# A change to a kernel

A Trainium2 kernel in Tile. Each change is traced through the code before it is run; then its result is given, and at the end why.

## The inputs

From the reference program:

~~~python
D_MODEL = 1024
BATCH = 1
SEQ = 1024
DEPTH = 1
GM_WIDTH = D_MODEL
GM_GROUPS = 8
GM_GROUP_DIM = GM_WIDTH // GM_GROUPS
GM_CHUNK = 128
SSM_D_INNER = 2 * D_MODEL
SSM_HEAD_DIM = 64
SSM_HEADS = SSM_D_INNER // SSM_HEAD_DIM
SSM_GROUPS = 8
SSM_HEADS_PER_GROUP = SSM_HEADS // SSM_GROUPS
SSM_STATE = 128
SSM_CONV = 4
SSM_CHUNK = 128
SSM_CONV_DIM = SSM_D_INNER + 2 * SSM_GROUPS * SSM_STATE
N_BRANCH = 2
SPLITS = (
    GM_WIDTH,
    2 * GM_WIDTH,
    3 * GM_WIDTH,
    3 * GM_WIDTH + SSM_D_INNER,
    3 * GM_WIDTH + SSM_D_INNER + SSM_CONV_DIM,
    3 * GM_WIDTH + SSM_D_INNER + SSM_CONV_DIM + SSM_HEADS,
    3 * GM_WIDTH + SSM_D_INNER + SSM_CONV_DIM + SSM_HEADS + D_MODEL,
)
N_IN = 3 * GM_WIDTH + SSM_D_INNER + SSM_CONV_DIM + SSM_HEADS + N_BRANCH * D_MODEL
EPS = 1e-6
kernel_name = "hybrid_gmlp_ssd_gated_merge"
_drawn_inputs = setup_inputs
def setup_inputs(seed: int = 0) -> dict:
    key = jax.random.key(seed)
    ks = jax.random.split(key, 24)
    nrm = jax.random.normal
    L, D = DEPTH, D_MODEL
    dt0 = jnp.exp(jax.random.uniform(ks[10], (L, SSM_HEADS), minval=np.log(1e-3), maxval=np.log(1e-1)))
    return {
        "x": nrm(ks[0], (BATCH, SEQ, D), jnp.float32),
        "c": nrm(ks[1], (BATCH, D), jnp.float32),
        "ada_w": nrm(ks[2], (L, D, 3 * D), jnp.float32) * D ** -0.5,
        "ada_b": 0.01 * nrm(ks[3], (L, 3 * D), jnp.float32),
        "norm_w": 1.0 + 0.1 * nrm(ks[4], (L, D), jnp.float32),
        "w_in": nrm(ks[5], (L, D, N_IN), jnp.float32) * D ** -0.5,
        "gm_ln_w": 1.0 + 0.1 * nrm(ks[6], (L, GM_WIDTH), jnp.float32),
        "gm_ln_b": 0.01 * nrm(ks[7], (L, GM_WIDTH), jnp.float32),
        "gm_ws": nrm(ks[8], (L, GM_GROUPS, GM_CHUNK, GM_CHUNK), jnp.float32) * GM_CHUNK ** -0.5,
        "gm_bs": 1.0 + 0.1 * nrm(ks[9], (L, GM_GROUPS, GM_CHUNK), jnp.float32),
        "conv_w": nrm(ks[11], (L, SSM_CONV, SSM_CONV_DIM), jnp.float32) * SSM_CONV ** -0.5,
        "conv_b": 0.01 * nrm(ks[12], (L, SSM_CONV_DIM), jnp.float32),
        "dt_bias": dt0 + jnp.log(-jnp.expm1(-dt0)),
        "a_log": jnp.log(jax.random.uniform(ks[13], (L, SSM_HEADS), minval=1.0, maxval=16.0)),
        "d_skip": 1.0 + 0.1 * nrm(ks[14], (L, SSM_HEADS), jnp.float32),
        "ssm_norm_w": 1.0 + 0.1 * nrm(ks[15], (L, SSM_D_INNER), jnp.float32),
        "w_proj_a": nrm(ks[16], (L, GM_WIDTH, D), jnp.float32) * GM_WIDTH ** -0.5,
        "w_proj_b": nrm(ks[17], (L, SSM_D_INNER, D), jnp.float32) * SSM_D_INNER ** -0.5,
        "w_out": nrm(ks[18], (L, D, D), jnp.float32) * D ** -0.5,
        "final_norm_w": 1.0 + 0.1 * nrm(ks[19], (D,), jnp.float32),
    }
def setup_inputs(seed=0):
    import zlib
    import numpy as np
    out = dict(_drawn_inputs(seed))
    spreads = {}
    factors = {'ada_b': 5.493,
     'gm_ln_w': 3.422,
     'gm_ln_b': 39.527,
     'conv_b': 24.003,
     'd_skip': 20.294,
     'gm_bs': 2.72}
    for name, (base, spread) in spreads.items():
        noise = np.random.default_rng([zlib.crc32(name.encode()), seed]).standard_normal(out[name].shape)
        drawn = base * np.exp(spread * noise) if base else spread * noise
        out[name] = __import__('jax').numpy.asarray(drawn.astype(out[name].dtype))
    for name, factor in factors.items():
        out[name] = (out[name] * factor).astype(out[name].dtype)
    return out
~~~

## The kernel

This version passes the check below. Parts that the changes do not touch are left out, as marked.

~~~python
from contextlib import ExitStack
import concourse.bass as bass
import concourse.tile as tile
from concourse import mybir
from concourse._compat import with_exitstack
from concourse.masks import make_identity
F32 = mybir.dt.float32
F32R = mybir.dt.float32r
I32 = mybir.dt.int32
AF = mybir.ActivationFunctionType
ALU = mybir.AluOpType
PSUM = bass.MemoryType.PSUM
DRAM = bass.MemoryType.DRAM
P = 128
D = 1024
S = 1024
KT = D // P
# ... lines 18 to 20 left out
NH = 32
HD = 64
EPS = 1e-6
COL_U, COL_V, COL_ZG = 0, 1024, 2048
COL_Z = 3072
COL_XBC = 5120
COL_DT = 9216
COL_GA, COL_GB = 9248, 10272
# ... lines 29 to 35 left out
):
    nc = tc.nc
    V, A, G, PE = nc.vector, nc.scalar, nc.gpsimd, nc.tensor
    ctx.enter_context(nc.allow_non_contiguous_dma(reason="small parameter vectors"))
    x, out = x[0], out[0]
    ada_w, w_in, gm_ws, gm_bs = ada_w[0], w_in[0], gm_ws[0], gm_bs[0]
# ... lines 42 to 53 left out
    th_d = dt_([2 * D, S], "th_d")
    dt_d = dt_([P, 512], "dt_d")
# ... lines 56 to 63 left out
    pin = tc.keep_in_program_order
    def mm(acc, l, r, first=True, last=True):
        pin(PE.matmul(acc, l, r, start=first, stop=last))
    def tp(dst, src, idn):
        pin(PE.transpose(dst, src, idn))
    def f32(t):
        return t.bitcast(F32)
    def load(dst, src):
        pin(nc.sync.dma_start(dst, src))
    def store(dst, src):
        nc.scalar.dma_start(dst, src)
# ... lines 75 to 79 left out
    G.affine_select(out=tri, in_=ones, compare_op=ALU.is_ge, fill=0.0, base=0,
                    pattern=[[1, P]], channel_multiplier=-1)
# ... lines 82 to 86 left out
        for _ in range(3):
# ... lines 88 to 90 left out
    par = cst([P, P], "par")
# ... lines 92 to 100 left out
    nacs = cst([P, NCH * NH], "nacs")
    cd = cst([P, NCH * NH], "cd")
# ... lines 103 to 105 left out
    snw = par2[:, 32:48]
    lnw = par2[:, 48:56]
    lnb = par2[:, 56:64]
# ... lines 109 to 155 stand in the diff
        V.memset(scz, 0.0)
        def load_pk():
            at = 0
            for src, n in [(c, 8), (norm_w, 8), (ada_b, 24)]:
# ... lines 160 to 195 stand in the diff
        warm(11)
        tp(pp[:, 0:P], pk, ident)
        pin(V.tensor_copy(par, pp[:, 0:P]))
        pin(V.tensor_scalar_add(par[:, 24:32], par[:, 24:32], 1.0))
        pin(A.activation(sc, par[:, 0:8], AF.Tanh, scale=0.5))
        pin(V.scalar_tensor_tensor(sc, sc, 1.0, par[:, 0:8], op0=ALU.add, op1=ALU.mult))
# ... lines 202 to 212 stand in the diff
        def modulation_product(n):
            pm, row = pms[n], mds[n]
# ... lines 215 to 280 stand in the diff
            pin(G.tensor_tensor(rs[:, bs], sq0[:, bs], nhalf[:, bs], op=ALU.pow))
        def normed(t, half, eng):
            part = xt[t][:, half * 512 : (half + 1) * 512]
# ... lines 284 to 298 stand in the diff
        matvec(0)
        warm(3)
        modulation_product(0)
        modulation(0)
        square(2)
        factors(0, 3)
# ... lines 305 to 400 stand in the diff
    wsp = wspool.__enter__()
    gmpool = tc.tile_pool(name="gmpool", bufs=1, side="right", reuse_waits="tile")
# ... lines 403 to 413 stand in the diff
        load(dsk, d_skip.to_broadcast([P, NH]))
        pkb = wide("pkb").rearrange("p (i q) -> p i q", q=P)
        G.memset(pkb[:, 0], 0.0)
        at = 0
        for src, n in [(conv_b, 32), (ssm_norm_w, 16), (gm_ln_w, 8), (gm_ln_b, 8)]:
            load(pkb[at : at + n, 0], src[0].rearrange("(r q) -> r q", q=P))
            at += n
        load(pkb[:, 1], conv_w[0].rearrange("k (i q) -> (k i) q", q=P))
        later(4, small_parameters2, pkb)
    def small_parameters2(pkb):
        pp = bank("pp1")
        for i in range(2):
            tp(pp[:, i * P : (i + 1) * P], pkb[:, i], ident)
        for i in range(2):
            V.tensor_copy((par2, cwt)[i], pp[:, i * P : (i + 1) * P])
# ... lines 429 to 454 stand in the diff
        a = {}
        for nm, col, k0 in (("11", c1, 0), ("21", c2, 0), ("22", c2, 4), ("12", c1, 4)):
            a[nm] = t = wt(f"a{nm}{name}", "ws", 8, F32)
            load(t.rearrange("p (k c) -> p k c", k=4),
                 w_in[k0 * P : (k0 + 4) * P, col : col + P].rearrange("(k p) c -> p k c", p=P))
        s1, s2, s4 = (wt(f"s{i}{name}", "ws", 8, F32) for i in (1, 2, 4))
        s3 = a["21"]
        parts = {"p1": a["11"], "p5": s1, "p6": s2, "p3": s4, "p2": a["12"], "p7": s3, "p4": a["22"]}
# ... lines 463 to 474 left out
        parts_of("p1", "p5", "p6", "p3", "p2", "p7", "p4")
        return ops
    def product(ps, l, bn, first=True):
        (lh, ll), (rh, rl) = l, bop[bn]
        for n, (lw, r) in enumerate(((lh, rh), (lh, rl), (ll, rh))):
            for k in range(4):
# ... lines 481 to 487 stand in the diff
        def out(f, *a):
            with tc.high_priority():
                keep(f(*a))
        def p2():
            pz = bank(f"z{name}")
            product(pz, ops["p2"], "b21")
            out(V.tensor_add, c1[:, 0:512], c1[:, 0:512], pz)
        px = psum.tile([P, 512], F32, name=f"x{name}", tag="px", bufs=2)
# ... lines 496 to 499 left out
        py = bank(f"y{name}")
        product(py, ops["p5"], "t1")
        c2 = wide(f"c2{name}") if p2r else None
        p5 = c2[:, 512:1024] if p2r else gm.tile([P, 512], F32, name=f"p5{name}", tag="p5")
# ... lines 504 to 528 left out
        def p4():
# ... lines 530 to 542 left out
    def dt_part1():
        dtt = wide("dtt2")
# ... lines 545 to 563 left out
        A.activation(e, e, AF.Exp, scale=-1.0)
# ... lines 565 to 582 left out
        V.scalar_tensor_tensor(pl, pl, 1.0, e, op0=ALU.add, op1=ALU.mult)
        V.tensor_scalar(dtr, dtr, 0.0, 0.5, op0=ALU.max, op1=ALU.mult)
# ... lines 585 to 616 left out
        G.affine_select(out=wsn, in_=wsn, compare_op=ALU.is_ge, fill=0.0, base=0,
                        pattern=[[0, NG], [-1, P]], channel_multiplier=1)
# ... lines 619 to 629 left out
        hi, lo, one = wide(f"{name}h", F32R), wide(f"{name}l", F32R), wide(f"{name}1", F32R)[:, 0:P]
# ... lines 631 to 674 left out
    def gated_weights(gb, i):
        j, q = divmod(i, 2)
        raw = wide(f"wog{i}")
# ... lines 678 to 706 left out
    def wb_parts(i, name, at, n, t):
        hl = pre.tile([P, n, 2, 2 * P], F32R, name=f"{name}{at}_{i}", tag=name)
# ... lines 709 to 717 left out
    def wb_sums(i):
        raw = wbr.pop(i)
        a11, a12, a22, a21 = (raw[:, n] for n in range(4))
        V.tensor_add(a22, a22, a21)
        V.tensor_sub(a21, a11, a21)
        V.tensor_sub(a11, a22, a11)
        V.tensor_sub(a12, a12, a11)
# ... lines 725 to 782 stand in the diff
        def part(nm, j):
            return res[nm][j // 2][:, j % 2 * 512 : (j % 2 + 1) * 512]
        def finished(nm, i):
# ... lines 786 to 792 left out
        def emptied(nm):
            with tc.high_priority():
                for j in range(4):
                    b = ps["x" if nm in ("p1", "p6", "p7", "p4") else "y"][j]
                    if nm in ("p1", "p5", "p6", "p4"):
                        to = {"p1": "c11", "p5": "c22", "p6": "c12", "p4": "c21"}[nm]
                        if j == 0:
                            result(to)
                        A.copy(part(to, j), b)
                    else:
                        to = {"p3": "c12", "p7": "c22", "p2": "c11"}[nm]
                        V.tensor_add(part(to, j), part(to, j), b)
# ... lines 805 to 835 stand in the diff
                    ps["y"] = [bank(f"vz{j}") for j in range(4)]
            run_tasks()
    def v_stats():
        for ch in range(NCH):
            V.bn_aggr(mv[:, ch, :], bst[:, ch])
        V.tensor_scalar_add(vr[:, 0, :], mv[:, :, 1], EPS)
        rsqrt(vr[:, 1, :], vr[:, 0, :], vr[:, 2, :])
        V.scalar_tensor_tensor(vr[:, 2, :], mv[:, :, 0], -1.0, vr[:, 1, :], op0=ALU.mult, op1=ALU.mult)
# ... lines 844 to 850 left out
    def mix(g):
# ... lines 852 to 854 left out
        for q in range(2):
            pm = bank(f"mix{g}_{q}")
# ... lines 857 to 898 left out
    convs = []
    for g in range(NG):
        convs.append((f"cb{g}", COL_XBC + (24 + g) * P, COL_XBC + (16 + g) * P,
                      conv_done(24 + g, g, 0), conv_done(16 + g, g, 1), None))
        convs.append((f"x{g}", COL_XBC + 2 * g * P, COL_XBC + (2 * g + 1) * P,
                      conv_done(2 * g, g, 2), conv_done(2 * g + 1, g, 3), None))
    light = []
# ... lines 906 to 922 stand in the diff
    nstep = [0]
    work, last, posts = [], {}, []
    def link(key, f):
# ... lines 926 to 938 left out
    class Group:
# ... lines 940 to 965 left out
        def decay(self, s):
            dcy, sub = self.pre[s][1], fac(nacs, self.g, s)
            for i in range(2):
                for h in range(HPG):
                    link("A", lambda: A.activation(dcy[:, h, i, :], dcy[:, h, i, :], AF.Exp,
                                                   bias=sub[:, i, h : h + 1]))
        def prep(self, s):
            g, nm = self.g, f"{self.g}_{s}"
            sl, dcy, ea = self.pre[s]
            px, pc = bank(f"px{nm}"), bank(f"pc{nm}")
# ... lines 976 to 984 left out
            link("V", lambda: V.tensor_tensor(d3, d3, pc[:, 0:256].unsqueeze(1).to_broadcast([P, HPG, 256]), op=ALU.mult))
            for v, f in (("xd", dthq), ("xe", dde)):
                t = p2x.tile([P, 512], F32, name=f"{v}{nm}", tag=v, bufs=3)
                link("V", lambda: V.tensor_tensor(t.rearrange("p (i h w) -> p i h w", i=2, h=HPG), x4,
                                    fac(f, g, s).unsqueeze(3).to_broadcast([P, 2, HPG, HD]), op=ALU.mult))
                xs.append(t)
            bn = p2x.tile([P, 256], F32, name=f"bn{nm}", tag="bn", bufs=3)
# ... lines 992 to 1015 left out
                link("V", lambda: V.scalar_tensor_tensor(y1[:, j], sl[:, 2 + j], dskt[:, 2 * g + j : 2 * g + j + 1],
                                           yi[:, j * 256 : (j + 1) * 256], op0=ALU.mult, op1=ALU.add))
# ... lines 1018 to 1025 left out
                link("G", lambda: G.tensor_mul(v3(self.next), v3(self.st),
                                 fac(cd, self.g, s)[:, i].unsqueeze(2).to_broadcast([P, HPG, HD])))
# ... lines 1028 to 1030 left out
                link("V", lambda: V.tensor_copy(self.next, sp[:, 0:256]))
            else:
                link("V", lambda: V.tensor_add(self.next, self.next, sp[:, i * 256 : (i + 1) * 256]))
# ... lines 1034 to 1050 left out
                self.yz[s // 2] = p2r.tile([P, 2, 512], F32, name=f"yz{nm}", tag="w4", bufs=4)
# ... lines 1052 to 1054 left out
            link("V", lambda: V.tensor_tensor(m[:, :, t0:], yn.rearrange("p (j l) -> p j l", j=2)[:, :, t0:], ea[:, :, t0:],
                                op=ALU.mult))
            link("G", lambda: G.tensor_add(y1[:, :, t0:], y1[:, :, t0:], m[:, :, t0:]))
            link("G", lambda: G.tensor_mul(yz, y1, sl[:, 4:6]))
# ... lines 1059 to 1073 left out
            link("G", lambda: G.tensor_add(self.late[0], self.late[0], self.late[1]))
        def squares(self, q, sq):
            for j in range(2):
                link("A", lambda: A.activation(sq[j], sq[j], AF.Square))
            work.append((slot[0] + 3, self.sum, q, sq))
        def sum(self, q, sq):
            link("G", lambda: G.tensor_add(sq[0], sq[0], sq[1]))
            later(2, posts.append, (self, q, sq[:1]))
        def post2(self, q, sq):
# ... lines 1083 to 1087 left out
            keep = pin if late else lambda i: i
# ... lines 1089 to 1132 left out
            later(4 + 5 * n, decays, n + 1)
            g, s = order[n]
            later(13 + n, groups[g].prep, s)
# ... lines 1136 to 1146 stand in the diff
        return hp.tile([P, 512], dt, name=name, tag=tag or room.pop(0))
    def ring(n):
        return [room.pop(0) for _ in range(n)], [0]
    def turn(r, name, dt=F32R):
        tags, at = r
        at[0] += 1
        return take(name, tags[(at[0] - 1) % len(tags)], dt)
# ... lines 1154 to 1173 left out
    def wa_block(dd):
        was[dd] = []
        for i, wr in enumerate(war.pop(dd)):
            wh, wl = turn(wah_r[0], f"wah{dd}_{i}"), turn(wal_r[0], f"wal{dd}_{i}")
# ... lines 1178 to 1180 left out
        for i, (wh, wl, wr) in enumerate(was[dd]):
# ... lines 1182 to 1201 left out
            for k in range(2, 6):
                ya_operand(k)
    todo = jobs + tail
# ... lines 1205 to 1216 stand in the diff
        if n == 0:
            later(5, stats)
        if n == NPRE:
            gxpool.__exit__(None, None, None)
            prepool = tc.tile_pool(name="prepool", bufs=1, side="right", reuse_waits="tile")
            pre = prepool.__enter__()
# ... lines 1223 to 1227 left out
        if n == len(jobs):
# ... lines 1229 to 1233 left out
            p2rpool = tc.tile_pool(name="p2r", bufs=1, side="right", reuse_waits="tile")
            p2r = p2rpool.__enter__()
# ... lines 1236 to 1239 left out
        if n + 2 == len(todo):
            wspool.__exit__(None, None, None)
            p2xpool = tc.tile_pool(name="p2x", bufs=1, side="right", reuse_waits="tile")
# ... lines 1243 to 1254 left out
    p2qpool = tc.tile_pool(name="p2q", bufs=1, side="right", reuse_waits="tile")
    p2q = p2qpool.__enter__()
    def proj_a():
        for dd in range(KT):
            if dd + 2 < KT:
                wa_load(dd + 2)
            ths, pms = [], []
# ... lines 1262 to 1266 left out
            for k in range(KT):
                wh, wl = was[dd][k // 4]
# ... lines 1269 to 1278 left out
            keep = pin if dd == KT - 1 else lambda i: i
# ... lines 1280 to 1306 left out
        for _ in range(n):
# ... lines 1308 to 1389 left out
    units = [(nm, k) for nm in ("p1", "p3", "p6", "p5", "p7", "p2", "p4") for k in range(KT)]
    aops, bops, raws = {}, {}, {}
    fresh = {"p1": (0, 0), "p3": (KT, 1), "p6": (0, 1), "p2": (KT, 0)}
    def loads(u):
        nm, k = units[u]
        if nm in fresh:
# ... lines 1396 to 1398 left out
        if nm in WB:
            load(f32(t), wb_d[k][:, WB[nm]])
        else:
            raws[u] = raw = gate_slot(f"{nm}r{k}") if nm == "p1" else slot_tile(f"{nm}r{k}")
            n = k if nm == "p1" else KT + k
            load(raw, w_proj_b[n * P : (n + 1) * P, 0:512])
    def operands(u):
        nm, k = units[u]
        if nm in fresh:
            n, h = fresh[nm]
            y_norm(n + k, h)
        b11, b12 = yt[k, 0], yt.get((k, 1))
        b21, b22 = yt.get((KT + k, 0)), yt.get((KT + k, 1))
        t = {"p1": b11, "p2": b21, "p5": b12, "p3": b22, "p6": b22, "p7": b11, "p4": b21}[nm]
        if nm == "p6":
            V.tensor_sub(b22, b22, b12)
        elif nm == "p5":
            V.tensor_sub(b12, b12, b11)
        elif nm == "p7":
            V.tensor_sub(b11, b22, b11)
        hi, lo = turn(bh_r, f"{nm}bh{k}"), turn(bl_r, f"{nm}bl{k}")
        keep = pin if u < 4 else lambda i: i
        keep(A.copy(hi, t))
        keep(V.tensor_sub(lo, t, f32(hi)))
        bops[u] = hi, lo
        if nm == "p3":
            V.tensor_add(b22, b22, b11)
        if nm not in WB:
            a, raw = aops[u], raws.pop(u)
            keep(A.copy(a[:, 0], raw))
            keep(V.tensor_sub(a[:, 1], raw, f32(a[:, 0])))
        if nm == "p5":
            give(f"yn{k}_1")
        elif nm == "p7":
            give(f"yn{k}_0")
        elif nm == "p2":
            give(f"p2r{k}")
            V.tensor_sub(b21, b21, b22)
            give(f"yn{KT + k}_1")
        elif nm == "p4":
            give(f"yn{KT + k}_0")
    def multiply(u, ps):
        nm, k = units[u]
        first = nm in ("p1", "p5", "p2", "p3")
        a, (bh, bl) = aops.pop(u), bops.pop(u)
# ... lines 1444 to 1469 left out
    raw, opa, opb, freed = {}, {}, {}, {}
    def split(nm, j, last=True):
        t, name = raw.pop((nm, j)) if last else raw[nm, j]
        hi, lo = place(f"{nm}h{j}"), place(f"{nm}l{j}")
        A.copy(hi[0], t)
        i = V.tensor_sub(lo[0], t, f32(hi[0]))
        opa[nm, j], freed[nm, j] = (hi[0], lo[0]), [hi, lo]
        if last and name:
            give(name)
        return i
# ... lines 1480 to 1482 left out
        acc = psx[j] if c is None else c
        V.scalar_tensor_tensor(dst, th, 1.0, acc, op0=ALU.add, op1=ALU.mult)
        V.tensor_add(dst, dst, ma)
        nm = (("a11", "a21"), ("a12", "a22"))[b // 4][h]
        raw[nm, j] = dst, name
# ... lines 1488 to 1507 left out
        hi, t = place(f"wh{nm}{j}"), wor.pop((nm, j))
# ... lines 1509 to 1515 left out
    LEAD, LOAD = 4, 6
# ... lines 1517 to 1532 left out
    for tags, _ in (wah_r[0], wal_r[0], tha_r):
        room.extend(tags)
    ps1.__exit__(None, None, None)
    ps3 = tc.tile_pool(name="ps3", bufs=1, space=PSUM, reuse_waits="tile")
    psb = ps3.__enter__()
    psx = psy = None
    sums, more = {}, []
# ... lines 1540 to 1542 left out
    for u, (nm, k) in enumerate(units):
# ... lines 1544 to 1569 left out
        if nm in ("p7", "p2", "p4") and k % 2 == (nm != "p4"):
# ... lines 1571 to 1579 left out
                        V.tensor_add(sums["p3", j], sums["p3", j], psx[j])
                    elif nm == "p5":
                        V.tensor_add(sums["p3", j], sums["p3", j], sums["p5", j])
                        more.append((j, 1, sums["p3", j], f"p3_{j}"))
                    elif nm == "p7":
                        V.tensor_add(sums["p5", j], sums["p5", j], psx[j])
                        more.append((4 + j, 1, sums["p5", j], f"p5_{j}"))
                    elif nm == "p2":
                        V.tensor_add(sums["p1", j], sums["p1", j], psy[j])
# ... lines 1589 to 1592 left out
    part = dthq[:, 0:16]
# ... lines 1594 to 1599 left out
        for _ in range(3):
# ... lines 1601 to 1606 left out
        (ah, al), (bh, bl) = opa[nm, j], [p[0] for p in opb[bn, j]]
# ... lines 1608 to 1643 left out
    acc = {"x": banks("ox", "y"), "y": banks("oy", "x")}
    junk = gate_slot("junk")
    for nm, bn, pn, first, t0, c, done in PRODUCTS:
        ps = acc[pn]
# ... lines 1648 to 1691 left out
    lo, hi = slice(0, 256), slice(256, 512)
    ps, r = acc["y"], rows[3]
# ... lines 1694 to 1729 left out
def kernel(**inputs):
# ... lines 1731 to 1737 left out
    for name in _INS:
        a = _np.ascontiguousarray(inputs[name])
        arrays[f"in_{name}_dram"] = a
        args.append(nc.dram_tensor(f"in_{name}_dram", a.shape, _mybir.dt.from_np(a.dtype), kind="ExternalInput").ap())
    for i, (shape, dtype) in enumerate(_OUTS):
        dt = _mybir.dt.from_np(_np.dtype(dtype))
        args.append(nc.dram_tensor(f"out_{i}_dram", shape, dt, kind="ExternalOutput").ap())
# ... lines 1745 to 1749 left out
~~~

## The check

Each version is built for the chip and then run in the instruction-level simulator with its race detector on. The run must end, and the outputs must be finite and agree with the reference within bounds. A version can fail by a data race, a semaphore race, a deadlock, NaN or inf, wrong values, a read of memory that it has not written, or a refusal by the build. The simulator fills memory that was never written with NaN and refuses most reads of bytes that still belong to an earlier tile. Tile gives a tile its slot at its first write; tiles of one tag take their slots in the order in which the code first writes them, while other ready work may be reordered; a deadlock over slots is found when the kernel is built.

## Change 1, to the kernel above

~~~diff
--- before.py
+++ after.py
@@ -109,47 +109,84 @@
     hpool = tc.tile_pool(name="hpool", bufs=1, reuse_waits="tile")
     hp = hpool.__enter__()
     BN = ("b11", "t1", "t2", "b22", "t3", "b21", "t4")
-    bop = {}
-    for nm in BN:
-        bop[nm] = [[hp.tile([P, 512], F32R, name=f"{nm}{v}{k}", tag=f"{nm}{v}{k}") for k in range(4)] for v in "hl"]
-    KS = (0, 4, 1, 5, 2, 6, 3, 7)
-    W0 = 256
-    NB0 = 2
-    ps0 = tc.tile_pool(name="ps0", bufs=1, space=PSUM)
-    psum0 = ps0.__enter__()
-    def ax(name, tag="pm"):
-        return psum0.tile([P, 512], F32, name=name, tag=tag, bufs=2 if tag == "px" else 1)
+    bop = {nm: [[None] * 4, [None] * 4] for nm in BN}
+    def opnd(nm, v, k):
+        if bop[nm][v][k] is None:
+            tag = f"{nm}{'hl'[v]}{k}"
+            bop[nm][v][k] = hp.tile([P, 512], F32R, name=tag, tag=tag)
+        return bop[nm][v][k]
+    ps1 = tc.tile_pool(name="ps1", bufs=1, space=PSUM, reuse_waits="tile")
+    psum = ps1.__enter__()
+    pending, pairs_done = [], []
+    def bank(name):
+        if pairs_done:
+            pairs_done.append(name)
+            if len(pairs_done) % 4 == 2:
+                return psum.tile([P, 512], F32, name=name, tag="px", bufs=2)
+        return psum.tile([P, 512], F32, name=name, tag="bk", bufs=6)
+    tasks = []
+    slot = [0]
+    def later(delay, f, *a):
+        tasks.append((slot[0] + delay, f, a))
+    def run_tasks():
+        slot[0] += 1
+        due = [t for t in tasks if t[0] <= slot[0]]
+        for t in due:
+            tasks.remove(t)
+            t[1](*t[2])
     hfs = {}
-    def last_split(nm):
-        hi, lo, t = bop[nm][0][3], bop[nm][1][3], hfs[{"t1": (3, 0), "t2": (7, 1), "t3": (3, 1), "t4": (7, 0)}[nm]]
-        pin(A.copy(hi, t))
-        pin(V.tensor_sub(lo, t, f32(hi)))
-    def last_sum(i):
-        b11, b12, b21, b22 = (hfs[3 + 4 * (j // 2), j % 2] for j in range(4))
-        pin(V.tensor_sub(*((b11, b12, b11), (b12, b22, b12), (b22, b22, b11), (b21, b21, b22))[i]))
     w4pool = tc.tile_pool(name="w4pool", bufs=1, side="right", reuse_waits="tile")
     w4p = w4pool.__enter__()
     w4 = [w4p, 6]
     def wide(name, dt=F32):
         return w4[0].tile([P, S], dt, name=name, tag="w4", bufs=w4[1])
+    def split(nm, k, t):
+        hi, lo = opnd(nm, 0, k), opnd(nm, 1, k)
+        pin(A.copy(hi, t))
+        pin(V.tensor_sub(lo, t, f32(hi)))
+    def t1_part(k):
+        pin(V.tensor_sub(hfs[k, 0], hfs[k, 1], hfs[k, 0]))
+        split("t1", k, hfs[k, 0])
+    def t3_part(k):
+        pin(G.tensor_sub(hfs[k, 1], hfs[k + 4, 1], hfs[k, 1]))
+        split("t3", k, hfs[k, 1])
+    def b22_part(k):
+        split("b22", k, hfs[k + 4, 1])
+    def t2_part(k):
+        pin(G.tensor_sub(hfs[k + 4, 1], hfs[k + 4, 1], hfs[k, 0]))
+        split("t2", k, hfs[k + 4, 1])
+    def b21_part(k):
+        split("b21", k, hfs[k + 4, 0])
+    def t4_part(k):
+        pin(G.tensor_sub(hfs[k + 4, 0], hfs[k + 4, 0], hfs[k + 4, 1]))
+        split("t4", k, hfs[k + 4, 0])
+    V_OPS = (("p1", "b11", "x"), ("p5", "t1", "y"), ("p6", "t2", "x"), ("p3", "b22", "y"), ("p7", "t3", "x"),
+             ("p2", "b21", "y"), ("p4", "t4", "x"))
+    v_units = [(nm, k) for nm, _, _ in V_OPS for k in range(4)]
+    wops = {}
+    vps = {"x": [psum.tile([P, 512], F32, name=f"vx{j}", tag="px", bufs=2) for j in range(2)]}
+    vps["x"] += [bank(f"vx{j}") for j in (2, 3)]
+    def v_unit(u):
+        nm, k = v_units[u]
+        _, bn, pn = V_OPS[u // 4]
+        (bh, bl), (wh, wl) = (bop[bn][v][k] for v in range(2)), wops.pop(u)
+        for j in range(4):
+            for n, (l, r) in enumerate(((bh, wh), (bl, wh), (bh, wl))):
+                pin(PE.matmul(vps[pn][j], l[:, j * P : (j + 1) * P], r, start=nm in ("p1", "p5", "p2") and n + k == 0,
+                              stop=n == 2 and k == 3, skip_group_check=nm not in ("p1", "p5", "p2")))
+                yield
     with tc.tile_pool(name="p0", bufs=1, reuse_waits="tile") as p0:
-        pxs = {(0, 0): ax("px0_0", "px")}
-        pp = ax("pp")
-        pd = ax("pd", "pd")
-        accw = [psum0.tile([P, 1024], F32, name=f"acc{i}", tag=f"acc{i}") for i in range(NB0)]
-        accs = [[t[:, 0:512], t[:, 512:1024]] for t in accw]
+        pp = bank("pp")
+        pd = bank("pd")
         xt = [p0.tile([P, D], F32, name=f"x{t}", tag=f"x{t}") for t in range(NCH)]
-        aw, wk = {}, {}
-        pms, mds, hhs = {}, {}, {}
-        def aw_tile(n):
-            return p0.tile([P, KT, 2, P], F32, name=f"aw{n}", tag="aw", bufs=2)
+        aw, pms, mds, pxs, raws = {}, {}, {}, {}, {}
+        AW = (("b21", 0), ("b21", 1), ("b22", 0), ("b22", 1), ("t2", 0), ("t2", 1), ("b21", 0), ("b21", 1))
         hf2 = {}
         def hf_tile(k, h):
             if k not in hf2:
                 hf2[k] = wide(f"hf{k}")
             return hf2[k][:, h * 512 : (h + 1) * 512]
-        aw[0] = aw_tile(0)
-        hfs[0, 0] = hf_tile(0, 0)
+        junk, junk2 = wide("junk"), wide("junk2")
         pk = p0.tile([P, P], F32, name="pk", tag="pk")
         V.memset(pk, 0.0)
         scz = p0.tile([P, KT, 32], F32, name="scz", tag="scz")
@@ -160,36 +197,47 @@
                 load(pk[at : at + n, :], src[0].rearrange("(r q) -> r q", q=P))
                 at += n
         def load_aw(n):
-            k = KS[n]
-            if n:
-                aw[n] = aw_tile(n)
-            for j in range(2):
-                load(aw[n][:, :, j, :],
-                     ada_w[:, j * D + k * P : j * D + (k + 1) * P].rearrange("(k p) c -> p k c", p=P))
-        def load_w0(n):
-            k = KS[n]
-            raw = p0.tile([P, W0], F32, name=f"w0r{n}", tag="w0r", bufs=2)
-            hi = p0.tile([P, W0], F32R, name=f"w0h{n}", tag="w0h", bufs=2)
-            lo = p0.tile([P, W0], F32R, name=f"w0l{n}", tag="w0l", bufs=2)
-            load(raw, w_in[k * P : (k + 1) * P, COL_GA : COL_GA + W0])
-            wk[n] = (raw, hi, lo)
-        def split_w0(n):
-            raw, hi, lo = wk[n]
-            pin(A.copy(hi, raw))
-            pin(V.tensor_sub(lo, raw, f32(hi)))
+            nm, v = AW[n]
+            aw[n] = [hp.tile([P, 4, P], F32, name=f"aw{n}_{i}", tag=f"{nm}{'hl'[v]}{i}") for i in range(4)]
+            for i in range(2):
+                for j in range(2):
+                    load(aw[n][2 * i + j], ada_w[i * 512 : (i + 1) * 512, j * D + n * P : j * D + (n + 1) * P]
+                         .rearrange("(k p) c -> p k c", p=P))
         def load_x(ts):
             for t in ts:
                 load(xt[t], x[t * P : (t + 1) * P, :])
+        def load_v(u):
+            nm, k = v_units[u]
+            raws[u] = []
+            for r, c in {"p1": ((0, 0),), "p5": ((0, 1), (4, 1))}[nm]:
+                w = p0.tile([P, 512], F32, name=f"av{u}_{r}", tag="av", bufs=8)
+                load(w, w_in[(r + k) * P : (r + k + 1) * P, COL_V + c * 512 : COL_V + (c + 1) * 512])
+                raws[u].append(w)
+        def v_operand(u):
+            nm, k = v_units[u]
+            q = raws.pop(u)
+            t = q[-1]
+            if nm == "p5":
+                pin(V.tensor_add(t, q[0], t))
+            hi, lo = (hp.tile([P, 512], F32R, name=f"{nm}{v}{k}", tag=f"t4{v}{k}") for v in "hl")
+            pin(A.copy(hi, t))
+            pin(V.tensor_sub(lo, t, f32(hi)))
+            wops[u] = hi, lo
+        wd = p0.tile([P, KT, NH], F32, name="wd", tag="wd")
         load_aw(0)
         load_pk()
         load_x(range(4))
-        load_w0(0)
+        load_v(0)
+        load_aw(1)
+        load_v(1)
+        load_aw(2)
         load_x(range(4, NCH))
-        load_aw(1)
-        load_w0(1)
-        wd = p0.tile([P, KT, NH], F32, name="wd", tag="wd")
-        def late_loads():
-            load(wd, w_in[:, COL_DT : COL_DT + NH].rearrange("(k p) c -> p k c", p=P))
+        load_v(2)
+        load_aw(3)
+        load_v(3)
+        load(wd, w_in[:, COL_DT : COL_DT + NH].rearrange("(k p) c -> p k c", p=P))
+        load_aw(4)
+        load_aw(5)
         def warm(n):
             for _ in range(n):
                 mm(pd[:, 0:P], ident, ones)
@@ -202,11 +250,13 @@
         pin(V.tensor_scalar_mul(sc, sc, 0.5))
         pin(V.tensor_copy(scz[:, :, 0:1], sc.unsqueeze(2)))
         def matvec(n):
-            pms[n] = pm = ax(f"pm{n}")
+            pms[n] = pm = bank(f"pm{n}")
             for i in range(KT):
                 q = i % 4
-                mm(pm[32 * q : 32 * q + 32, 0:256], scz[:, i, :], aw[n][:, i].rearrange("p j c -> p (j c)"),
-                   i < 4, i >= 4)
+                for j in range(2):
+                    pin(PE.matmul(pm[32 * q : 32 * q + 32, j * P : (j + 1) * P], scz[:, i, :],
+                                  aw[n][2 * (i // 4) + j][:, i % 4], start=i < 4 and j == 0, stop=i >= 4 and j == 1,
+                                  skip_group_check=True))
             row = p0.tile([P, 256], F32, name=f"row{n}", tag="row", bufs=2)
             pin(A.copy(row, pm[:, 0:256]))
             mds[n] = row
@@ -215,66 +265,41 @@
             for j in range(2):
                 mm(pm[:, 256 + j : 257 + j], row[:, j * P : (j + 1) * P], ones[:, 0:1])
         def modulation(n):
-            k, pm = KS[n], pms[n]
-            md = p0.tile([P, 2], F32, name=f"md{n}", tag="md", bufs=3)
-            pin(V.tensor_add(md[:, 0:1], pm[:, 256:257], par[:, 16 + k : 17 + k]))
-            pin(V.scalar_tensor_tensor(md[:, 1:2], pm[:, 257:258], par[:, 24 + k : 25 + k], par[:, 8 + k : 9 + k],
+            pm = pms.pop(n)
+            md = p0.tile([P, 2], F32, name=f"md{n}", tag="md", bufs=8)
+            pin(V.tensor_add(md[:, 0:1], pm[:, 256:257], par[:, 16 + n : 17 + n]))
+            pin(V.scalar_tensor_tensor(md[:, 1:2], pm[:, 257:258], par[:, 24 + n : 25 + n], par[:, 8 + n : 9 + n],
                                        op0=ALU.add, op1=ALU.mult))
             mds[n] = md
-        def transposes(n, h):
-            k = KS[n]
-            px = pxs[n, h] if n + h == 0 else ax(f"px{n}_{h}", "px")
+        def transposes(k, h):
+            pxs[k, h] = px = bank(f"px{k}_{h}")
             for i in range(4):
                 tp(px[:, i * P : (i + 1) * P], xt[4 * h + i][:, k * P : (k + 1) * P], ident)
-            pxs[n, h] = px
-        def rows_of_h(n, h):
-            k, md, px = KS[n], mds[n], pxs[n, h]
-            if k < 4 and h:
-                b12 = wide(f"b12_{k}", F32R)
-                hh, hl = b12[:, 0:512], b12[:, 512:1024]
-            else:
-                nm = ("b11" if k < 4 else ("b21", "b22")[h])
-                hh, hl = bop[nm][0][k % 4], bop[nm][1][k % 4]
-            if n + h:
-                hfs[k, h] = hf_tile(k, h)
-            hf = hfs[k, h]
-            if n + h:
-                for t in (hh, hf):
-                    pin(A.activation(t, px, AF.Identity, scale=md[:, 1:2], bias=md[:, 0:1]))
-            else:
+        def rows_of_h(k, h):
+            md, px = mds[k], pxs.pop((k, h))
+            hfs[k, h] = hf = hf_tile(k, h)
+            if k + h == 0:
+                hh, hl = opnd("b11", 0, k), opnd("b11", 1, k)
                 pin(V.tensor_scalar(hf, px, md[:, 1:2], md[:, 0:1], op0=ALU.mult, op1=ALU.add))
                 pin(V.tensor_copy(hh, hf))
-            pin(V.tensor_sub(hl, hf, f32(hh)))
-            hhs[n, h] = (hh, hl)
-        def t_split(nm, k, t):
-            hi, lo = bop[nm][0][k], bop[nm][1][k]
-            pin(A.copy(hi, t))
-            pin(V.tensor_sub(lo, t, f32(hi)))
-        def t_sum(k, i):
-            b11, b12, b21, b22 = (hfs[k + 4 * (j // 2), j % 2] for j in range(4))
-            a, b, c = ((b11, b12, b11), (b12, b22, b12), (b22, b22, b11), (b21, b21, b22))[i]
-            pin(V.tensor_sub(a, b, c))
-        def t_part(k, nm):
-            t_split(nm, k, hfs[{"t1": (k, 0), "t3": (k, 1), "t2": (k + 4, 1), "t4": (k + 4, 0)}[nm]])
-        def first_products(n):
-            raw, wh, wl = wk[n]
-            for h in halves(n):
-                hh, hl = hhs[n, h]
-                for lw, r in ((wh, hh), (wl, hh), (wh, hl)):
-                    for i, c0 in enumerate((0, P)):
-                        mm(accs[i][h], lw[:, c0 : c0 + P], r, n == 0 and lw is wh and r is hh,
-                           n == KT - 1 and r is hl)
-                        yield
-        def dt_products(k):
-            for q, (kk, h) in enumerate(((k, 0), (k + 4, 0), (k, 1), (k + 4, 1))):
-                mm(pd[32 * q : 32 * q + 32, :], wd[:, kk, :], hfs[kk, h], k == 0, k == 3)
-        def halves(n):
-            return (0, 1) if KS[n] < 4 or n == 1 else (1, 0)
+                pin(V.tensor_sub(hl, hf, f32(hh)))
+                return
+            if k < 4 and h == 0:
+                hh, hl = opnd("b11", 0, k), opnd("b11", 1, k)
+                pin(A.activation(hh, px, AF.Identity, scale=md[:, 1:2], bias=md[:, 0:1]))
+            pin(A.activation(hf, px, AF.Identity, scale=md[:, 1:2], bias=md[:, 0:1]))
+            if k < 4 and h == 0:
+                pin(V.tensor_sub(hl, hf, f32(hh)))
+        def dt_products(m):
+            for q, (k, h) in enumerate(((2 * m, 0), (2 * m + 1, 0), (2 * m, 1), (2 * m + 1, 1))):
+                mm(pd[32 * q : 32 * q + 32, :], wd[:, k, :], hfs[k, h], m == 0, m == 3)
         sq0 = p0.tile([P, NCH], F32, name="sq0", tag="sq0")
         rs = p0.tile([P, NCH], F32, name="rs", tag="rs")
-        junk = p0.tile([P, D], F32, name="junk", tag="junk")
         def square(t):
             pin(A.activation(junk, xt[t], AF.Square, accum_out=sq0[:, t : t + 1]))
+        def square_v(t):
+            pin(V.scalar_tensor_tensor(junk2, xt[t], 1.0, xt[t], op0=ALU.mult, op1=ALU.mult,
+                                       accum_out=sq0[:, t : t + 1]))
         def factors(a, b):
             bs = slice(a, b)
             pin(V.tensor_scalar(sq0[:, bs], sq0[:, bs], 1.0 / D, EPS, op0=ALU.mult, op1=ALU.add))
@@ -284,15 +309,16 @@
             if eng is A:
                 pin(A.mul(part, part, rs[:, t : t + 1]))
             else:
-                pin(V.tensor_scalar_mul(part, part, rs[:, t : t + 1]))
-        def squares(a, b):
-            for t in range(a, b):
-                square(t)
-            factors(a, b)
-        junk2 = wide("junk2")
-        def square_v(t):
-            pin(V.scalar_tensor_tensor(junk2, xt[t], 1.0, xt[t], op0=ALU.mult, op1=ALU.mult,
-                                       accum_out=sq0[:, t : t + 1]))
+                pin(eng.tensor_scalar_mul(part, part, rs[:, t : t + 1]))
+        p1 = (None for u in range(4) for _ in v_unit(u))
+        def run(n):
+            for _ in range(n):
+                next(p1)
+        def head(k):
+            matvec(k)
+            transposes(k, 0)
+            modulation_product(k)
+            modulation(k)
         warm(4)
         square(0)
         square_v(1)
@@ -305,96 +331,100 @@
         square_v(3)
         factors(3, 4)
         normed(0, 0, A)
-        pin(A.copy(wk[0][1], wk[0][0]))
         for t in range(1, 4):
             normed(t, 0, V)
-        pin(V.tensor_sub(wk[0][2], wk[0][0], f32(wk[0][1])))
+        v_operand(0)
         warm(10)
         transposes(0, 0)
         rows_of_h(0, 0)
-        load_aw(2)
-        load_w0(2)
-        late_loads()
-        start = first_products(0)
-        for _ in range(6):
-            next(start)
+        head(1)
+        rows_of_h(1, 0)
+        v_operand(1)
+        run(6)
+        head(2)
+        run(6)
+        rows_of_h(2, 0)
+        v_operand(2)
         for t in range(4, 7):
             square(t)
-        normed(0, 1, V)
+        square_v(7)
         factors(4, 7)
-        square_v(7)
         factors(7, 8)
+        run(6)
+        head(3)
+        run(6)
         normed(4, 0, A)
-        normed(5, 0, A)
-        normed(6, 0, V)
-        normed(1, 1, V)
-        normed(7, 0, V)
-        normed(2, 1, V)
-        normed(3, 1, V)
-        warm(10)
+        for t in range(5, 8):
+            normed(t, 0, V)
+        rows_of_h(3, 0)
+        v_operand(3)
+        run(4)
         transposes(0, 1)
         rows_of_h(0, 1)
-        transposes(1, 0)
-        for t in (4, 5):
-            normed(t, 1, V)
-        matvec(1)
-        split_w0(1)
-        for _ in range(2):
-            next(start)
-        modulation_product(1)
-        modulation(1)
-        for t in (6, 7):
-            normed(t, 1, V)
-        rows_of_h(1, 0)
-        for _ in start:
-            pass
-        def prepare(n):
-            a, b = halves(n)
-            k = (n - 2) // 2
-            def second():
-                modulation_product(n)
-                transposes(n, b)
-                if n % 2 == 0:
-                    dt_products(k)
-                modulation(n)
-                if n % 2:
-                    t_sum(k, 2)
-                    t_sum(k, 3)
-                rows_of_h(n, a)
-                if n % 2 == 0:
-                    t_sum(k, 0)
-                rows_of_h(n, b)
-                if n % 2:
-                    t_part(k, "t3")
-                    t_part(k, "t2")
-                else:
-                    t_sum(k, 1)
-            if n == 2:
-                return {
-                    4: lambda: (transposes(1, 1), rows_of_h(1, 1), matvec(n)),
-                    8: lambda: (transposes(n, a), second()),
-                }
-            return {2: lambda: (matvec(n), transposes(n, a)), 7: second}
-        def between(n, at):
-            if n == KT - 1 and at == 6:
-                dt_products(3)
-            elif at == 2 and n > 1:
-                k = (n - 2) // 2
-                if n % 2:
-                    t_part(k, "t4")
-                else:
-                    t_part(k, "t1")
-        for n in range(1, KT):
-            todo = prepare(n + 1) if n + 1 < KT else {}
-            for at, _ in enumerate(first_products(n), 1):
-                if at == 1 and n + 2 < KT:
-                    load_aw(n + 2)
-                    load_w0(n + 2)
-                if at in todo:
-                    todo[at]()
-                if at == 2 and n < KT - 1:
-                    split_w0(n + 1)
-                between(n, at)
+        run(4)
+        transposes(1, 1)
+        rows_of_h(1, 1)
+        matvec(4)
+        run(4)
+        modulation_product(4)
+        modulation(4)
+        for t in range(4):
+            normed(t, 1, (V, G)[t % 2])
+        dt_products(0)
+        t1_part(0)
+        run(4)
+        transposes(2, 1)
+        rows_of_h(2, 1)
+        t1_part(1)
+        run(4)
+        transposes(3, 1)
+        rows_of_h(3, 1)
+        matvec(5)
+        for t in range(4, 8):
+            normed(t, 1, (V, G)[t % 2])
+        load_aw(6)
+        load_aw(7)
+        for u in range(4, 8):
+            load_v(u)
+        run(4)
+        modulation_product(5)
+        modulation(5)
+        transposes(4, 0)
+        rows_of_h(4, 0)
+        dt_products(1)
+        t1_part(2)
+        transposes(4, 1)
+        rows_of_h(4, 1)
+        matvec(6)
+        transposes(5, 0)
+        rows_of_h(5, 0)
+        t3_part(0)
+        modulation_product(6)
+        modulation(6)
+        transposes(5, 1)
+        rows_of_h(5, 1)
+        t1_part(3)
+        matvec(7)
+        dt_products(2)
+        transposes(6, 0)
+        rows_of_h(6, 0)
+        v_operand(4)
+        t3_part(1)
+        modulation_product(7)
+        modulation(7)
+        transposes(6, 1)
+        rows_of_h(6, 1)
+        transposes(7, 0)
+        rows_of_h(7, 0)
+        v_operand(5)
+        transposes(7, 1)
+        rows_of_h(7, 1)
+        dt_products(3)
+        dtt = p0.tile([P, 512], F32, name="dtt", tag="dtt")
+        pin(V.tensor_copy(dtt, pd))
+        store(dt_d, dtt)
+        v_operand(6)
+        v_operand(7)
     wpool = tc.tile_pool(name="wpool", bufs=1, reuse_waits="tile")
     wp = wpool.__enter__()
     wspool = tc.tile_pool(name="wspool", bufs=1, reuse_waits="tile")
@@ -403,11 +433,6 @@
     gm = gmpool.__enter__()
     gxpool = tc.tile_pool(name="gxpool", bufs=1, side="right", reuse_waits="tile")
     gx = gxpool.__enter__()
-    def first_gate(i):
-        sg = wide(f"sg{i}")
-        for h in range(2):
-            A.activation(sg[:, h * 512 : (h + 1) * 512], accs[i][h], AF.Tanh, scale=0.5)
-        later(2 + i, store, th_d[i * P : (i + 1) * P, :], sg)
     def small_parameters():
         load(dtb, dt_bias.to_broadcast([P, NH]))
         load(abc, a_log.to_broadcast([P, NH]))
@@ -429,26 +454,6 @@
         for hh in range(2):
             part = slice(hh * HD, (hh + 1) * HD)
             V.tensor_copy(dskt[part, :], dsk.rearrange("p (i h) -> p i h", h=2)[part, :, hh])
-    def first_dt():
-        dtt = wide("dtt")[:, 0:512]
-        pin(V.tensor_copy(dtt, pd))
-        later(2, store, dt_d, dtt)
-    def bank(name):
-        if pairs_done:
-            pairs_done.append(name)
-            if len(pairs_done) % 4 == 2:
-                return psum.tile([P, 512], F32, name=name, tag="px", bufs=2)
-        return psum.tile([P, 512], F32, name=name, tag="bk", bufs=6)
-    tasks = []
-    slot = [0]
-    def later(delay, f, *a):
-        tasks.append((slot[0] + delay, f, a))
-    def run_tasks():
-        slot[0] += 1
-        due = [t for t in tasks if t[0] <= slot[0]]
-        for t in due:
-            tasks.remove(t)
-            t[1](*t[2])
     def wt(name, tag, bufs, dt=F32R):
         return (wsp if tag == "ws" else wp).tile([P, 512], dt, name=name, tag=tag, bufs=bufs)
     def pair_weights(name, c1, c2):
@@ -481,7 +486,6 @@
                 pin(PE.matmul(ps, lw[:, k * P : (k + 1) * P], r[k], start=first and n + k == 0,
                               stop=n == 2 and k == 3, skip_group_check=not first))
         run_tasks()
-    pending, pairs_done = [], []
     def pair(name, ops, done1, done2, after=None, whole=False):
         keep = pin if name in first_c1 and not p2r else lambda i: i
         after = after or (lambda n: None)
@@ -725,58 +729,43 @@
         wb_parts(i, "wbb", 0, 2, raw[:, 2:4])
         later(2, wb_parts, i, "wbb", 2, 2, raw[:, 0:2])
     def v_block():
-        V_OPS = (("p1", "b11", "x"), ("p5", "t1", "y"), ("p6", "t2", "x"), ("p3", "b22", "y"), ("p7", "t3", "x"),
-                 ("p2", "b21", "y"), ("p4", "t4", "x"))
-        units = [(nm, k) for nm, _, _ in V_OPS for k in range(4)]
-        kept, wops, pair_of = {}, {}, {}
-        early = 6
+        kept, pair_of = {}, {}
         def quadrant(nm, k):
             r, c = {"11": (0, 0), "21": (0, 1), "22": (4, 1), "12": (4, 0)}[nm]
             w = wt(f"av{nm}_{k}", "ws", 8, F32)
             load(w, w_in[(r + k) * P : (r + k + 1) * P, COL_V + c * 512 : COL_V + (c + 1) * 512])
             return w
+        QS = {"p6": ("11", "21", "22"), "p3": ("12",), "p7": ("11", "21"), "p2": ("12",), "p4": ("22",)}
         def loads(u):
-            nm, k = units[u]
-            live[0] += 2 if nm in ("p5", "p7") else 1
-            pair_of[u] = [quadrant(q, k) for q in {"p1": ("11",), "p5": ("21", "22"), "p6": ("11",), "p3": ("12",),
-                                                    "p7": ("11", "21"), "p2": ("12",), "p4": ("22",)}[nm]]
+            nm, k = v_units[u]
+            live[0] += len(QS[nm])
+            pair_of[u] = [quadrant(q, k) for q in QS[nm]]
         def operands(u):
-            nm, k = units[u]
+            nm, k = v_units[u]
             q = pair_of.pop(u)
-            keep = pin if u < early else lambda i: i
             t = q[-1]
-            if nm == "p5":
-                keep(V.tensor_add(t, q[0], t))
+            if nm == "p6":
+                G.tensor_add(t, q[1], t)
+                V.tensor_sub(t, t, q[0])
                 kept[k] = t
-            elif nm == "p6":
-                t = kept[k]
-                keep(V.tensor_sub(t, t, q[0]))
             elif nm == "p3":
                 t = kept.pop(k)
-                keep(V.tensor_sub(t, q[0], t))
+                V.tensor_sub(t, q[0], t)
             elif nm == "p7":
-                keep(V.tensor_sub(t, q[0], t))
+                V.tensor_sub(t, q[0], t)
             hi, lo = wt(f"{nm}v{k}h", "wh", 8), wt(f"{nm}v{k}l", "wl", 8)
-            keep(A.copy(hi, t))
-            keep(V.tensor_sub(lo, t, f32(hi)))
+            A.copy(hi, t)
+            V.tensor_sub(lo, t, f32(hi))
             wops[u] = hi, lo
-            live[0] -= {"p1": 1, "p5": 1, "p6": 1, "p3": 2, "p7": 2, "p2": 1, "p4": 1}[nm]
+            live[0] -= {"p6": 2, "p3": 2, "p7": 2, "p2": 1, "p4": 1}[nm]
             ahead()
-        live, loaded = [0], [0]
+        live, loaded = [0], [8]
         def ahead():
-            while loaded[0] < len(units) and live[0] + (2 if units[loaded[0]][0] in ("p5", "p7") else 1) <= 8:
+            while loaded[0] < len(v_units) and live[0] + len(QS[v_units[loaded[0]][0]]) <= 8:
                 loads(loaded[0])
                 loaded[0] += 1
-        LEAD = 3
         ahead()
-        operands(0)
-        operands(1)
-        first_dt()
-        first_gate(0)
-        first_gate(1)
-        open_banks()
-        ps = {"x": [psum.tile([P, 512], F32, name=f"vx{j}", tag="px", bufs=2) for j in range(2)]}
-        ps["x"] += [bank(f"vx{j}") for j in (2, 3)]
+        ps = vps
         res = {}
         def result(nm):
             res[nm] = [wide(f"v{nm}{i}") for i in range(2)]
@@ -805,31 +794,22 @@
             if nm in ("p3", "p7", "p2", "p4"):
                 for i in range(2):
                     later(1 + i, finished, to, i)
-        for u, (nm, k) in enumerate(units):
-            _, bn, pn = V_OPS[u // 4]
+        parts = [(b22_part, 0), (t2_part, 0), (b22_part, 1), (t2_part, 1)]
+        parts += [(f, k) for k in (2, 3) for f in (t3_part, b22_part, t2_part)]
+        parts += [(f, k) for k in range(4) for f in (b21_part, t4_part)]
+        for u in range(4, len(v_units)):
+            nm, k = v_units[u]
             if u == 4:
                 ps["y"] = [bank(f"vy{j}") for j in range(4)]
-            at = [(u, n, j) for j in range(4) for n in range(3)]
-            if u == 0:
-                ends = [(0, 2, 0), (0, 2, 1)] + [(0, n, j) for j in (2, 3) for n in range(3)]
-                at = [(i, n, j) for i in range(2) for n in range(2) for j in range(2)] + ends
-            elif u == 1:
-                at = [(1, 2, 0), (1, 2, 1)] + [(1, n, j) for j in (2, 3) for n in range(3)]
-            for i, n, j in at:
-                (bh, bl), (wh, wl) = (bop[bn][v][units[i][1]] for v in range(2)), wops[i]
-                l, r = ((bh, wh), (bl, wh), (bh, wl))[n]
-                pin(PE.matmul(ps[pn][j], l[:, j * P : (j + 1) * P], r, start=nm in ("p1", "p5", "p2") and n + units[i][1] == 0,
-                              stop=n == 2 and k == 3, skip_group_check=nm not in ("p1", "p5", "p2")))
-            if u:
-                wops.pop(u)
-            if u < 3:
-                operands(2 + u)
-            if 0 < u < 5:
-                last_split((None, "t1", "t3", "t2", "t4")[u])
-            if u < 4:
-                last_sum(u)
-            if u > 1 and u + LEAD < len(units):
-                operands(u + LEAD)
+            for _ in v_unit(u):
+                pass
+            for f, kk in parts[:2 + (u in (6, 7))]:
+                f(kk)
+            del parts[:2 + (u in (6, 7))]
+            if u == 6:
+                emptied("p1")
+            if u + 4 < len(v_units):
+                operands(u + 4)
             if k == 3:
                 emptied(nm)
                 if nm == "p3":
@@ -906,17 +886,17 @@
     for g in range(NG):
         light.append((f"z{g}", COL_Z + 2 * g * P, COL_Z + (2 * g + 1) * P, z_done(g, 0), z_done(g, 1), None))
     gpairs = []
-    for i in range(2, 16, 2):
+    for i in range(0, 16, 2):
         gpairs.append((f"g{i}", gcol(i), gcol(i + 1), gate_done(i), gate_done(i + 1), None))
     for g in range(NG):
         jobs.append(convs.pop(0))
         jobs.append((f"uz{g}", COL_ZG + g * P, COL_U + g * P, zg_done(g), u_done(g), g))
-    light = [p for q in zip(light, gpairs[:5] + [None] * 3) for p in q if p]
+    light = [p for q in zip(light, gpairs[:6] + [None] * 2) for p in q if p]
     while convs:
         jobs.append(convs.pop(0))
-        for _ in range(1 if len(convs) in (1, 4, 7) else 2):
+        for _ in range(1 if len(convs) in (1, 4) else 2):
             jobs.append(light.pop(0))
-    tail = gpairs[5:]
+    tail = gpairs[6:]
     def fac(t, g, s):
         return t.rearrange("p (c h) -> p c h", h=NH)[:, 2 * s : 2 * s + 2, HPG * g : HPG * (g + 1)]
     NSET = 5
@@ -1136,11 +1116,11 @@
     def stats():
         v_stats()
         mix_load(0)
-    later(216, dt_part1)
-    later(25, small_parameters)
-    later(30, mix_weights)
+    later(212, dt_part1)
+    later(21, small_parameters)
+    later(26, mix_weights)
     for k in range(KT):
-        later(68 + 10 * k, gate_part, [k])
+        later(64 + 10 * k, gate_part, [k])
     yas, was, war, ya_raw, ya_tags = [], {}, {}, {}, {}
     room = [f"{nm}{v}{k}" for nm in BN for v in "hl" for k in range(4)]
     def take(name, tag=None, dt=F32R):
@@ -1205,12 +1185,7 @@
     held = []
     NPRE = 16
     pre = None
-    p2r = ps1 = psum = None
-    def open_banks():
-        nonlocal ps1, psum
-        ps0.__exit__(None, None, None)
-        ps1 = tc.tile_pool(name="ps1", bufs=1, space=PSUM, reuse_waits="tile")
-        psum = ps1.__enter__()
+    p2r = None
     v_block()
     ops = pair_weights(*todo[0][:3])
     for n, (name, _, _, d1, d2, g) in enumerate(todo):
~~~

### Trace

1. The diff, in order.
- Operands: `bop` starts with `None` entries and `opnd` fills it lazily. `ps0` goes; `ps1` opens at once with tag `bk` (6 banks) and tag `px` (2 banks). `bank`, `tasks` and `later` move up. New part functions `t1_part`, `t3_part`, `b22_part`, `t2_part`, `b21_part`, `t4_part` read `hfs`. `v_unit` and `vps` are new.
- p0: `aw` moves to hp tags b21, b22 and t2; `junk` moves from p0 to `wide`; `load_w0` gives way to `load_v` and `v_operand` (tag `t4..`).
- Modulation: `KS` goes, so rows are made in the order 0,1,2,...,7. The quadrant products change and `first_products` goes.
- Prologue: unit p1 is spread over `run(n)` calls. `dtt` is stored from p0.
- Later: `first_gate` and `first_dt` go. `v_block` starts at unit 4 and drains a `parts` list. The gate pairs start at 0, and the delays drop by 4.

2. PSUM. Is it more than 8 banks? Tags are `bk` 6 and `px` 2, so 8. Long-lived in `bk` are pd, vx2 and vx3. The other three rotate: pp ends with the copies into `par`; pm(n) ends at `modulation(n)`; px(k,h) ends at `rows_of_h(k, h)`. Around `head(1)`, pm1 and px1_0 are live, two of three. At `matvec(6)` with px5_0, again two. That fits.

3. The generator `p1`. Units 0..3 times 4 j times 3 n make 48 yields. The `run` calls sum 6+6+6+6 = 24, then 4 six times = 24, so 48. Unit 1 starts at the 13th next: `v_operand(1)` and `rows_of_h(1, 0)` come before the first run. Unit 2 starts at the 25th, the first `run(4)`: `v_operand(2)` and `rows_of_h(2, 0)` precede it. Unit 3 starts at the 37th, and `v_operand(3)` and `rows_of_h(3, 0)` precede. Start flags: k = 0 and n = 0 for each j, one bank each, so no group's start flag clears another's bits. `emptied("p1")` at u = 6 comes before p6 adds into the same banks at u = 8. No bad read here.

4. `aw` on hp tags. `aw[6]` takes b21h0..3 after `aw[0]`, whose reader `matvec(0)` comes earlier. `aw[4]` and `aw[5]` hold t2 until `matvec(5)`; the t2 operands are first written in `v_block`. `aw[7]` in b21l is read by `matvec(7)`, before `b21_part(0)`. The shape [P,4,P] F32 is 2048 bytes, like [P,512]. The t4 tags hold p1 operands, then p5 operands: `v_operand(4)` writes after `v_unit(0)`'s last matmul in code order. This closes.

5. dt products. m = 0 reads `hfs` of k 0 and 1 and stands before `t1_part(0)` overwrites hfs[0,0]. m = 1 reads k 2 and 3, before `t1_part(2)`. m = 2 and m = 3 read 4..7, which no earlier part overwrites. Quadrants 0 and 1 carry h = 0, and 2 and 3 carry h = 1, as before. Closed.

6. The `w4` slots. `w4 = [w4p, 6]` is unchanged, and `wide` allocates with `bufs=w4[1]`: six slots of 4 KiB. The new users in order of first write are junk (`square(0)`), junk2 (`square_v(1)`), hf0, hf1, hf2, hf3. That makes six. junk and junk2 are last used by `square(6)` and `square_v(7)`, before `head(3)`; hf4 and hf5 can then take their slots. At `rows_of_h(5, 0)` the slots hold hf0..hf5.

7. Question: which slot does hf6 get, at `rows_of_h(6, 0)`? The earliest candidate is hf0. Its readers after `rows_of_h(0, 0)` are:
- `dt_products(0)` and `t1_part(0)`, done.
- `t3_part(0)`, which rewrites and splits hfs[0,1], done.
- `t2_part(0)`: `pin(G.tensor_sub(hfs[k + 4, 1], hfs[k + 4, 1], hfs[k, 0]))`, which reads hfs[0,0], a half of hf0.
This last one stands in the `parts` list and is issued in `v_block` at u = 4, after the whole prologue. So hf0 is not free at hf6. hf1, hf2 and hf3 have the same later reader `t2_part(k)`, and hfs[1,1], hfs[2,1] and hfs[3,1] also wait for `t3_part`.

8. Question: can `t2_part(0)` run before hf6's write? The tensor_sub overwrites hfs[4,1], which `b22_part(0)` reads first with `pin(A.copy(hi, t))` and a pinned V subtraction. The write of hf6 is `pin(A.activation(hf, px, ...))` on the same ScalarE, earlier in program order; the Trainium skill (PSUM page) gives the ScalarE queue as strict FIFO, and `pin` is `tc.keep_in_program_order`. So hf6's activation waits for hf0's release, the release waits for the Pool subtraction, that waits for the ScalarE copy, and the copy stands behind hf6's activation. This is a cycle, and it arises on every schedule.

9. Check against the passing order. There `KS` gave 0,4,1,5,..., and `t_sum` and `t_part` finished the pairs k, k+4 for k = 0, 1, 2 close to their making (`last_sum` and `last_split` took the last pair), so six slots were enough. In the new order all eight hf tiles must be live when `v_block` begins: `t2_part(0..3)` needs hfs[0..3,0], and `b21_part(0..3)` needs hfs[4..7,0]. Eight are needed against six slots. No printed line raises `w4[1]` before this point: old lines 109 to 298 are either in the diff or printed.

10. Space: p0 loses aw (16 KiB), the w0 tiles (6 KiB) and junk (4 KiB), and gains av (8 × 2 KiB) and dtt (2 KiB); the hp tags keep their sizes. SBUF does not grow. The new GpSimd operations touch SBUF only, so none of their operands is in PSUM, which GpSimd cannot access.

11. Remaining lines: the pair list now has gates 0..15, eight pairs, six in light and two in tail. Light holds 8+6 = 14; convs left after eight are popped are 8, giving 2 each less one at lengths 1 and 4, so 14. The count agrees.

12. Weighing: PSUM, operand order and counts hold. The `w4` ring has a certain fault: hf6 has no slot until work ordered after it runs. The forecast is that slot allocation deadlocks when the kernel is built.

Verdict before the run: it deadlocks (chance of passing: 4 in 100).

### Result

The version deadlocked.

~~~text
DeadlockException: Deadlock detected!
Tile hf6_748 (needed by I-749, InstActivation from kernel.py::290) is waiting for a slot of tag 'w4' of pool 'w4pool' (bufs=6); all of that tag's slots are held by hf0_342, hf1_377, hf2_428, hf3_491, hf4_656, hf5_697.
Tile px7_0_771 (needed by I-772, InstMatmult from kernel.py::68) is waiting for a slot of tag 'bk' of pool 'ps1' (bufs=6); all of that tag's slots are held by pd_176, pm7_720, px6_0_743, px6_1_765, vx2_170, vx3_171.
If the tiles on a line above must be live at the same time, raise bufs= for their tag or give some of them another tag.
  line 1720, in kernel: with _tile.TileContext(nc, schedule_with_timeline_sim=True) as tc:
~~~

## Trying a fix

Steps 7 and 8 already found this: hf6_748 waits on 'w4' (bufs=6) held by hf0_342 to hf5_697; px7_0_771 only queues behind px6_0_743. The repair must issue b22_part and t2_part for k 0 and 1 before hf6 and hf7.

~~~diff
--- before.py
+++ after.py
@@ -407,8 +407,12 @@
         matvec(7)
         dt_products(2)
+        b22_part(0)
+        t2_part(0)
         transposes(6, 0)
         rows_of_h(6, 0)
         v_operand(4)
         t3_part(1)
+        b22_part(1)
+        t2_part(1)
         modulation_product(7)
         modulation(7)
@@ -795,6 +799,5 @@
                 for i in range(2):
                     later(1 + i, finished, to, i)
-        parts = [(b22_part, 0), (t2_part, 0), (b22_part, 1), (t2_part, 1)]
-        parts += [(f, k) for k in (2, 3) for f in (t3_part, b22_part, t2_part)]
+        parts = [(f, k) for k in (2, 3) for f in (t3_part, b22_part, t2_part)]
         parts += [(f, k) for k in range(4) for f in (b21_part, t4_part)]
         for u in range(4, len(v_units)):
~~~

hf0 and hf1 are released before hf6 and hf7; t3_part and dt_products(2) still read hfs[4,1] and hfs[5,1] unmodified, and b22 and t2 tags are past matvec(5). In v_block seven parts are done by u = 6 and ten by u = 7, freeing hf2 to hf5 for c11 and c22, and the rest by u = 9. No space is added. The risk is a hidden fault in the larger change or in left-out lines. Chance of passing: 77 in 100.

The patched version passed the check.

The patched version was not run on a chip. The pass confirms the reordering as a whole, no hunk alone. The cause's "only queues behind px6_0_743" is false: the message also lists pm7_720 and px6_1_765 as holders. The patch cures the fault and keeps the change. It gives up deferring four splits and two subtractions to `v_block`. The try says that all of `t2_part` must come first, which asks for too much: `t2_part`'s subtraction is hf0's or hf1's last reader, so by the printed readers the t2 splits could have stayed in `v_block`.

## Why change 1 failed

The deciding rule comes from the message and the code: a tile's slot frees only after its last access (here a read), and here the pinned ScalarE copy stays behind hf6's activation on its engine. Before the change, `KS` made rows k and k + 4 next to each other, and `t_sum` (for the last pair `last_sum`) took their differences soon after.

The px7_0 line likely follows from the first. px6_0 waits for the blocked rows, and the pinned V work of `v_operand(4)`, behind a ScalarE copy, holds back `modulation(7)` and so pm7.

On a chip. The build stops while the instructions are being ordered, so no program exists and nothing reaches a chip.

The trace in hindsight. The forecast of the trace was right. Steps 7 and 8 decided it and hold. Recounted: 24 + 24 = 48 yields, 14 light pairs, and 26 KiB dropped from p0 against 18 KiB of av and dtt. Step 2 found that the banks fit in program order; the px7_0 line does not contradict this, since px6_0, px6_1 and pm7 are likely held by the stalled work. Step 9 leaned on the printed lines for `w4[1]`, and `bufs=6` in the message settles that. Its eight live tiles belong to the order in which the change issued the work; the patched version ends hf0 and hf1 earlier and passes with the same six slots.

To carry over. When a change postpones reads of tiles of a shared tag, or makes more such tiles before those reads, list each tile's last reader in program order and count the live tiles at each first write. Check whether that reader, or anything it waits for, must come after the waiting write. Here the reader is on Pool, and it is the ScalarE copy it waits for that stands behind the write.
